# A change to a kernel

A Trainium2 kernel in raw Bass. Each change is traced through the code before it is run; then its result is given, and at the end why.

## The inputs

From the reference program:

~~~python
D_MODEL = 2048
BATCH = 1
SEQ = 256
DEPTH = 1
DEC_BATCH = 8
DEC_SEQ = 16
PAST_LEN = 256
CHUNK = 64
N_META = 16
H_ATT = 4
DQK_ATT = 128
DV_ATT = 256
H_M = 4
DQK_M = 128
DV_M = 256
D_FF = 4 * D_MODEL
N_BUCKETS = 32
MAX_DISTANCE = 128
Q_BLOCK = 128
M_BLOCK = 64
EPS = 1e-6
NEG = -1e30
ATT_QK = H_ATT * 2 * DQK_ATT
ATT_V = H_ATT * DV_ATT
M_QK = H_M * DQK_M
M_V = H_M * DV_M
N_IN = 2 * ATT_QK + ATT_V + 2 * M_QK + M_V + 2 * H_M + M_V
kernel_name = 'hymba_diffattn_mlstm_stream_step'
_drawn_inputs = setup_inputs
def setup_inputs(seed: int = 0) -> dict:
    key = jax.random.key(seed)
    ks = jax.random.split(key, 32)
    f32 = jnp.float32
    def nrm(k, shape, s):
        return s * jax.random.normal(k, shape, f32)
    return {
        'x_prompt': nrm(ks[0], (BATCH, SEQ, D_MODEL), 1.0),
        'x_sample': nrm(ks[1], (DEC_BATCH, DEC_SEQ, D_MODEL), 1.0),
        'cache_k': nrm(ks[2], (DEPTH, DEC_BATCH, PAST_LEN, H_ATT, 2 * DQK_ATT), 1.0),
        'cache_v': nrm(ks[3], (DEPTH, DEC_BATCH, PAST_LEN, H_ATT, DV_ATT), 1.0),
        'state_C': nrm(ks[4], (DEPTH, DEC_BATCH, H_M, DV_M, DQK_M), 1.0),
        'state_n': nrm(ks[5], (DEPTH, DEC_BATCH, H_M, DQK_M), 1.0),
        'state_m': nrm(ks[6], (DEPTH, DEC_BATCH, H_M), 1.0),
        'meta_tokens': nrm(ks[7], (N_META, D_MODEL), 1.0),
        'rel_bias': nrm(ks[8], (N_BUCKETS, H_ATT), 0.5),
        'norm1_g': 1.0 + nrm(ks[9], (DEPTH, D_MODEL), 0.02),
        'w_in': nrm(ks[10], (DEPTH, D_MODEL, N_IN), D_MODEL ** -0.5),
        'b_i': nrm(ks[11], (DEPTH, H_M), 0.1),
        'b_f': 3.0 + nrm(ks[12], (DEPTH, H_M), 0.1),
        'q_norm_g': 1.0 + nrm(ks[13], (DEPTH, DQK_ATT), 0.02),
        'k_norm_g': 1.0 + nrm(ks[14], (DEPTH, DQK_ATT), 0.02),
        'lambda_q1': nrm(ks[15], (DEPTH, DQK_ATT), 0.1),
        'lambda_k1': nrm(ks[16], (DEPTH, DQK_ATT), 0.1),
        'lambda_q2': nrm(ks[17], (DEPTH, DQK_ATT), 0.1),
        'lambda_k2': nrm(ks[18], (DEPTH, DQK_ATT), 0.1),
        'subln_g': 1.0 + nrm(ks[19], (DEPTH, DV_ATT), 0.02),
        'mnorm_g': 1.0 + nrm(ks[20], (DEPTH, M_V), 0.02),
        'w_out': nrm(ks[21], (DEPTH, D_MODEL, D_MODEL), D_MODEL ** -0.5),
        'norm2_g': 1.0 + nrm(ks[22], (DEPTH, D_MODEL), 0.02),
        'w_up': nrm(ks[23], (DEPTH, D_MODEL, D_FF), D_MODEL ** -0.5),
        'w_down': nrm(ks[24], (DEPTH, D_FF, D_MODEL), D_FF ** -0.5),
    }
def setup_inputs(seed=0):
    import zlib
    import numpy as np
    out = dict(_drawn_inputs(seed))
    spreads = {}
    factors = {'q_norm_g': 4.987, 'k_norm_g': 2.852, 'subln_g': 5.732, 'mnorm_g': 8.0, 'norm2_g': 3.436}
    for name, (base, spread) in spreads.items():
        noise = np.random.default_rng([zlib.crc32(name.encode()), seed]).standard_normal(out[name].shape)
        drawn = base * np.exp(spread * noise) if base else spread * noise
        out[name] = __import__('jax').numpy.asarray(drawn.astype(out[name].dtype))
    for name, factor in factors.items():
        out[name] = (out[name] * factor).astype(out[name].dtype)
    return out
~~~

## The kernel

This version passes the check below. Parts that the changes do not touch are left out, as marked.

~~~python
import math
from contextlib import ExitStack
import concourse.bass as bass
from concourse import mybir
P = 128
D = 2048
KT = D // P
SEQ, BD, TD, PAST, META = 256, 8, 16, 256, 16
CHUNK = 64
NH, DQ, DV = 4, 128, 256
DFF = 4 * D
NS = BD * TD
NPR = META + SEQ
TOK = NS + NPR
ROWS = (NS, P, P, NPR - 2 * P)
# ... lines 16 to 18 left out
TAIL = ROWS[3]
# ... lines 20 to 26 left out
BUCKETS, MAXDIST = 32, 128
# ... lines 28 to 75 left out
HEAD_AT = (("rows", 0), ("decay", 0), ("scores", 1), ("expo", 1), ("ksw", 1), ("weigh", 3), ("cn", 4),
# ... lines 77 to 80 left out
DVX, DVN = DV + 2, DV + 4
# ... lines 82 to 94 left out
    last = 4 * (T_HEADS - T_M) - 1
# ... lines 96 to 106 left out
    last = 4 * (T_OUT - T_HEADS - 1)
# ... lines 108 to 119 left out
Y_STARTS = (NPR, META, META + P)
# ... lines 121 to 135 left out
def plan_banks():
# ... lines 137 to 168 left out
    for _, what, h in HEAD_PLAN:
        if what == "rows":
            u.add(("kn", h), 0)
# ... lines 172 to 190 left out
def build(nc, x_prompt, x_sample, cache_k, cache_v, state_C, state_n, state_m, meta_tokens, rel_bias, norm1_g,
# ... lines 192 to 197 left out
    with ctx:
        def sb(name, shape, dt=F32, scope=None):
            return (scope or ctx).enter_context(nc.sbuf_tensor(name, shape, dt))
# ... lines 201 to 223 left out
        C_T = sb("C_T", [P, BD, DVX])
# ... lines 225 to 232 left out
        o_rows = sb("o_rows", [P, 2, DV])
        ocol = sb("ocol", [P, 2, 6])
        with ExitStack() as s:
            C_blk = sb("C_blk", [P, BD, DV], scope=s)
        n_sq = sb("n_sq", [P, 2, TOK])
        n_y = sb("n_y", [P, 2, TOK])
        n_t = sb("n_t", [P, TOK])
        g1_rows = sb("g1_rows", [KT, P])
        g1 = sb("g1", [P, KT])
        g2 = sb("g2", [P, KT])
        g_q = sb("g_q", [P, 1])
        g_k = sb("g_k", [P, 1])
        g_sub = sb("g_sub", [P, 2])
        g_m = sb("g_m", [P, NH * 2])
        m0 = sb("m0", [NH, BD])
        m_out = sb("m_out", [NH, BD + 1])
        cols = sb("cols", [P, 2, 4, NH])
        emcol = sb("emcol", [P, 3, NH])
        hc = sb("hc", [P, 9, 3])
        lamv = sb("lamv", [P, 4])
        lamp = sb("lamp", [P, 2])
        lame = sb("lame", [P, 2])
        nlam = sb("nlam", [P, 1])
        st4 = sb("st4", [P, 6, 4])
        y_sq = sb("y_sq", [P, 3, 4])
        y_st = sb("y_st", [P, 7, 3])
        gate_b = sb("gate_b", [NH, 2])
        relb = sb("relb", [NH * BUCKETS, 1])
        with ExitStack() as s:
            xn = sb("xn", [P, 4, D], scope=s)
            diag = sb("diag", [P, 4, P], scope=s)
            gw_raw = sb("gw_raw", [P, KT, 8], scope=s)
            gw = sb("gw", [P, (KT + 1) * GATE_W], F32R, scope=s)
            gw_hi, gw_lo = (gw[:, 0:KT * GATE_W].rearrange("p (k n) -> p k n", n=GATE_W)[:, :, at:at + 8] for at in (0, GATE_LO))
            rb_b = sb("rb_b", [NH * BUCKETS, P], scope=s)
            oh = sb("oh", [NH * BUCKETS, SPAN], scope=s)
            rb_rows = sb("rb_rows", [P, NH, SPAN], scope=s)
        with ExitStack() as s:
            kc = sb("kc", [P, 4, 2 * PAST], scope=s)
            vc = sb("vc", [P, 2, 2, NH * DV], scope=s)
            with ExitStack() as s_n:
                n_hi = sb("n_hi", [P, 2, 2, TOK], F32R, scope=s_n)
                n_lo = sb("n_lo", [P, 2, 2, TOK], F32R, scope=s_n)
            kT = sb("kT", [P, 8, PAST], scope=s)
            w_sb = sb("w_sb", [P, 2, KEYS], scope=s)
            w_new = sb("w_new", [P, 2, P], scope=s)
            wT = sb("wT", [P, 2, 3, P], scope=s)
            s_sb = sb("s_sb", [P, 2, KEYS], scope=s)
            bias_s = sb("bias_s", [P, KEYS], scope=s)
            bias_p = sb("bias_p", [P, NH, sum(QKEYS)], scope=s)
            smx = sb("smx", [P, 4, 2], scope=s)
            ko = sb("ko", [P, 2, 13, 32], scope=s)
            amask = s_sb
        with ExitStack() as s:
            cB = sb("cB", [P, NH, TOK], scope=s)
            gmask = sb("gmask", [P, 2, P], scope=s)
            bmask = sb("bmask", [P, BD], scope=s)
# ... lines 290 to 303 stand in the diff
            n_new = sb("n_new", [P, 9, NH], scope=s)
            n_out = sb("n_out", [9 * NH, P], scope=s)
        x2g_hi = sb("x2g_hi", [P, KT, TOK], F32R)
        x2g_lo = sb("x2g_lo", [P, KT, TOK], F32R)
        acc = [ctx.enter_context(nc.psum_tensor(f"acc{i}", [P, 512], F32)) for i in range(2)]
        ssb = ctx.enter_context(nc.psum_tensor("ssb", [P, 512], F32))
        bank = [ctx.enter_context(nc.psum_tensor(f"bank{i}", [P, 512], F32)) for i in range(5)]
        bank.append(ssb)
        raw_landed = [sem(f"raw_landed{i}") for i in range(4)]
        hi_ready, lo_ready, w_used = sem("hi_ready"), sem("lo_ready"), sem("w_used")
        acc_free = sem("acc_free")
        full = [sem(f"bank_full{i}") for i in range(6)]
        free = [sem(f"bank_free{i}") for i in range(6)]
        names = {}
        def S(name):
            if name not in names:
                names[name] = sem(name)
            return names[name]
        def fill(e, key):
            b, n = uses[key]
            if n:
                e.wait_ge(free[b], n)
            return bank[b]
        def filled(ins, key):
            ins.then_inc(full[uses[key][0]], 1)
        def take(e, key):
            b, n = uses[key]
            e.wait_ge(full[b], n + 1)
            return bank[b]
        def taken(ins, key):
            ins.then_inc(free[uses[key][0]], 1)
        def read_out(e, *keys):
            for key in keys:
                b, n = uses[key]
                e.wait_ge(free[b], n + 1)
        def done(e, *keys):
            for key in keys:
                b, n = uses[key]
                e.wait_ge(full[b], n + 1)
        block = ctx.enter_context(nc.Block())
        def w_source(w, krow, col):
            return w[bass.ds(krow, 8 * P), bass.ds(col, P)].rearrange("(k p) n -> p k n", p=P)
        def load_tile(e, pair, j, w, krow, col, behind=None):
            for half in range(2):
                slot = 2 * j + half
                if not (isinstance(pair, int) and pair == 0):
                    e.wait_ge(lo_ready, 8 * pair + 4 * j + 2 * half - 6)
                e.dma_start(raw[:, slot], w_source(w, krow + half * 8 * P, col)).then_inc(raw_landed[slot], 16)
                if behind:
                    behind(half)
        def load_rows(e, pair, j, w, krow, col, behind=None):
            for half in range(2):
                slot = 2 * j + half
                e.wait_ge(lo_ready, 8 * pair + 4 * j + 2 * half - 6)
                src = w[bass.ds(krow + half * 2 * P, 2 * P), bass.ds(col, 4 * P)]
                e.dma_start(raw[:, slot].rearrange("p (k c) n -> p k (c n)", k=2),
                            src.rearrange("(k p) n -> p k n", p=P)).then_inc(raw_landed[slot], 16)
                if behind:
                    behind(half)
        def split_hi(e, pair, j, after=None):
# ... lines 364 to 374 left out
        def split_lo(e, pair, j, after=None):
# ... lines 376 to 382 left out
        def mm_tile(e, pair, j, hi, lo, before=None, after=None, at=slice(0, TOK), used=None, each=None):
# ... lines 384 to 406 left out
        def mm_out(e, t, after=None):
# ... lines 408 to 422 left out
            def products(q, r):
# ... lines 424 to 427 left out
                out, rows = out_banks(half, c)[r][:], slice(Y_STARTS[r], Y_STARTS[r] + P)
                e.matmul(out, a_hi[:, k, rows], hi_w, start=k % 8 == 0, stop=False, skip_group_check=True)
                e.matmul(out, a_hi[:, k, rows], lo_w, start=False, stop=False, skip_group_check=True)
                last = e.matmul(out, a_lo[:, k, rows], hi_w, start=False, stop=k % 8 == 7, skip_group_check=True)
# ... lines 432 to 455 left out
        def mm_down(e, g, c2, half, tail=False):
            def products(kq, q, r):
# ... lines 458 to 461 left out
                out, rows = down_banks[half][r][:], slice(Y_STARTS[r], Y_STARTS[r] + P)
                e.matmul(out, a_hi[:, k, rows], hi_w, start=k == 0, stop=False, skip_group_check=True)
                e.matmul(out, a_hi[:, k, rows], lo_w, start=False, stop=False, skip_group_check=True)
                last = e.matmul(out, a_lo[:, k, rows], hi_w, start=False, stop=k == KT - 1, skip_group_check=True)
# ... lines 466 to 483 left out
        def _(e):
# ... lines 485 to 494 left out
            dma(xn[0:TAIL, 3, later], x_prompt[0, 2 * P - META:SEQ, later], "x_small")
# ... lines 496 to 557 left out
            dma(vp[2 * P:NPR], av_rows[0:TAIL, 3], "v_stored")
# ... lines 559 to 564 left out
            dma(cB[:], bass.AP(tensor=gate_rows.tensor, offset=0, ap=[[0, P], [TOK, NH], [1, TOK]]), "ml_in")
            dma(gmask[:], gate_mask.rearrange("m p t -> p m t"), "ml_in")
            dma(bmask[:], seq_of_row, "ml_in")
# ... lines 568 to 588 left out
            for h in range(NH):
# ... lines 590 to 593 left out
                for j in range(4):
                    rows = slice(32 * j, 32 * j + 32)
                    dma(C_prompt[0, 0, h, :, rows].rearrange("(a p) d -> p a d", p=32), C_pout[rows], "Cp_stored")
# ... lines 597 to 607 left out
            for g in range(4):
                for out, at, rows in ((kp, 0, NPR), (ks, 288, NS)):
                    dma(out.rearrange("t (j d) -> j t d", d=P)[:, :, 32 * g:32 * g + 32], new_keys[g, :, at:at + rows],
# ... lines 611 to 710 left out
        def _(e):
            e.preload_act_table_set("natural_log_exp_and_others")
            e.dma_start(g1_rows[:], norm1_g[0].rearrange("(k p) -> k p", p=P)).then_inc(S("g1_in"), 16)
            for c in range(4):
# ... lines 715 to 720 left out
                if c == 0:
                    e.wait_ge(S("tail_zero"), 1)
                    e.dma_start(xn[0:TAIL, 3, cs], x_prompt[0, 2 * P - META:SEQ, cs]).then_inc(S("x_in0"), 16)
# ... lines 724 to 747 left out
            def gate_work():
                for slot, what, n in GATE_PLAN:
                    yield slot
                    if what == "lam":
                        b = take(e, "lam")
                        taken(e.activation(lame[:], b[:, 0:2], ACT.Exp), "lam")
# ... lines 754 to 770 left out
            def n_square(u):
                cols = pair_cols(u)
# ... lines 773 to 776 left out
                e.activation(n_sq[:, :, cols], zt[:, 2 * u:2 * u + 2, cols], ACT.Square).then_inc(S("n_sq_made"), 1)
                e.wait_ge(S("n_sq_made"), u + 1)
                e.activation(n_hi[:, u % 2, :, cols], n_sq[:, :, cols], ACT.Copy).then_inc(S("n_squared"), 1)
            def qk_norm(t, q):
                u = t - T_AV
                cols = pair_cols(u)
                if q == 0 and u + 1 < 8:
                    n_square(u + 1)
                elif q == 2:
                    if u:
                        e.wait_ge(S("n_done"), u)
                    for x in range(2):
                        b = take(e, ("n", u, x))
                        taken(e.activation(n_mean[:, x, cols], b[:, cols], ACT.Identity, scale=1.0 / DQ,
                                           bias=eps_col[:, 0:1]), ("n", u, x))
                    read_out(e, ("n", u, 0), ("n", u, 1))
                    e.activation(n_root[:, :, cols], n_mean[:, :, cols], ACT.Ln).then_inc(S("n_logged"), 1)
# ... lines 794 to 796 left out
                    e.activation(n_y[:, :, cols], n_root[:, :, cols], ACT.Exp, scale=-0.5).then_inc(S("n_rooted"), 1)
                    e.wait_ge(S("n_rooted"), u + 1)
                    e.activation(n_root[:, :, cols], n_y[:, :, cols], ACT.Square).then_inc(S("n_y2"), 1)
# ... lines 800 to 802 left out
            def att_work():
                for slot, what, n in ATT_PLAN:
# ... lines 805 to 819 left out
                    elif what == "turn":
# ... lines 821 to 827 left out
                        if len(wide) < len(parts):
                            x = len(wide)
                            ins = e.activation(wT[0:TAIL, n % 2, x], w[0:TAIL, x * P:(x + 1) * P], ACT.Copy)
                        taken(ins, ("w", step))
# ... lines 832 to 837 left out
                    elif what == "oroot":
# ... lines 839 to 845 left out
                        taken(e.activation(o_rows[:, n % 2], o[:, 0:DV], ACT.Copy, scale=c[:, 5:6]), ("o", step))
                    elif what == "oturn":
# ... lines 848 to 860 left out
                        taken(ins, ("oT", step))
# ... lines 862 to 865 left out
            def head_work():
                for slot, what, h in HEAD_PLAN:
                    yield slot
                    vo = None if what in ("take", "state_blocks") else mvo[:, h % 2]
                    if what == "rows":
                        if h == 0:
                            e.wait_ge(S("swm_made"), 1)
                        for half in range(2):
# ... lines 874 to 876 left out
                            e.activation(v_rows[:, 0:3, half * P:half * P + P],
                                         b[:, 0:3 * P].rearrange("p (r n) -> p r n", n=P), ACT.Copy)
                            ins = e.activation(v_rows[0:TAIL, 3, half * P:half * P + P], b[0:TAIL, 3 * P:4 * P],
                                               ACT.Copy)
                            taken(ins, (f"vn{half}", h))
                    elif what == "expo":
                        e.wait_ge(S("expo_pre"), h + 1)
                        for lo, hi_, r, n in ((0, P, 0, P), (P, EXPO_LATE, 1, P),
                                              (EXPO_LATE + P - META, EXPO_TAIL, 2, P),
                                              (EXPO_TAIL + P - TAIL, EXPO_TAIL + P, 3, TAIL)):
                            last = e.activation(expo[0:n, lo:hi_], expo[0:n, lo:hi_], ACT.Exp,
                                                bias=cols[0:n, 0, r, h:h + 1])
# ... lines 889 to 907 left out
                    elif what == "hroot":
# ... lines 909 to 915 left out
                        for x in range(3):
                            b = take(e, ("num", x, h))
                            taken(e.activation(h_rows[:, x], b[:, 0:DV], ACT.Copy, scale=hc[:, 8, x:x + 1]),
# ... lines 919 to 989 left out
        def _(e):
            tt, ts, stt = e.tensor_tensor, e.tensor_scalar, e.scalar_tensor_tensor
# ... lines 992 to 997 left out
            taken(e.tensor_copy(g1[:], b[:, 0:KT]), "g1")
            read_out(e, "g1")
            def x_lo(ks):
                for k in ks:
                    b = take(e, ("xT", k))
                    e.wait_ge(S("x_hi_made"), k + 1)
                    taken(stt(a_lo[:, k], b[:, 0:TOK], g1[:, k:k + 1], a_hi[:, k].bitcast(F32), ALU.mult, ALU.subtract),
# ... lines 1005 to 1013 left out
            ts(st4[:, 1], st4[:, 0], 1.0 / D, EPS, ALU.mult, ALU.add).then_inc(S("x_mean"), 1)
# ... lines 1015 to 1019 left out
            ts(st4[:, 2], st4[:, 2], -0.5, 1.5, ALU.mult, ALU.add).then_inc(S("x_nwt"), 1)
# ... lines 1021 to 1024 left out
            for r in range(4):
                last = ts(diag[:, r], ident[:], st4[:, 3, r:r + 1], None, ALU.mult)
            last.then_inc(S("diag_made"), 1)
            b = take(e, "rstd")
            taken(e.tensor_copy(rstd_x[:], b[:, 0:TOK]), "rstd")
# ... lines 1030 to 1049 left out
            def gate(n):
                if n == 0:
# ... lines 1052 to 1055 left out
                    taken(tt(gate8[0:2 * NH], gate8[0:2 * NH], lf[0:2 * NH], ALU.add), "gates")
                    read_out(e, "gates")
                    e.wait_ge(S("params"), 16 * 20)
                elif n == 1:
                    step(ts(ipre[0:NH], gate8[0:NH], gate_b[:, 0:1], None, ALU.add))
                elif n == 3:
                    e.wait_ge(S("f_moved"), 16)
                    step(ts(fpre[0:NH], fpre[0:NH], gate_b[:, 1:2], None, ALU.add))
# ... lines 1064 to 1081 left out
                elif n == 11:
                    step(tt(per(swrow), per(arow), per(crow)[:, :, TD - 1:TD].to_broadcast([NH, BD, TD]), ALU.add))
                    step(ts(swrow[0:NH, 0:NPR], arow[0:NH, 0:NPR], crow[0:NH, NPR - 1:NPR], None, ALU.add))
                elif n == 12:
                    tt(iwrow[0:NH, 0:NS].rearrange("h (b t) -> h b t", t=TD), per(crow),
                       m0[:].rearrange("h (b o) -> h b o", o=1).to_broadcast([NH, BD, TD]),
# ... lines 1088 to 1090 left out
                elif n == 17:
                    b = take(e, "gcols")
                    cols16 = cols[:].rearrange("p a r h -> p (a r) h")
# ... lines 1094 to 1097 left out
                    e.tensor_copy(cols16[0:TAIL, 3], psum16[0:TAIL, 3])
                    taken(e.tensor_copy(cols16[0:TAIL, 7], psum16[0:TAIL, 7]), "gcols")
            def gate_work():
                for slot, what, n in GATE_PLAN:
# ... lines 1102 to 1104 left out
                    elif what == "lamp":
                        tt(lamp[:, 0:1], lamv[:, 0:1], lamv[:, 1:2], ALU.mult)
                        tt(lamp[:, 1:2], lamv[:, 2:3], lamv[:, 3:4], ALU.mult).then_inc(S("lam_prod"), 1)
                        e.tensor_copy(rb_b[:], relb[:].to_broadcast([NH * BUCKETS, P])).then_inc(S("rb_b_made"), 1)
# ... lines 1109 to 1112 left out
                    elif what == "rb":
                        for h in range(NH):
                            b = take(e, ("rb", h, n))
                            taken(ts(rb_rows[:, h, NPR * n:NPR * (n + 1)], b[:, 0:NPR], 1.0 / ATT_SCALE, None, ALU.mult),
# ... lines 1117 to 1144 left out
            def qk_norm(t, q):
                u = t - T_AV
                cols = pair_cols(u)
# ... lines 1148 to 1151 left out
                elif q == 3:
                    e.wait_ge(S("n_y2"), u + 1)
                    stt(n_root[:, :, cols], n_root[:, :, cols], -0.5, n_mean[:, :, cols], ALU.mult,
                        ALU.mult).then_inc(S("n_nwt"), 1)
                    e.wait_ge(S("n_nwt"), 2 * u + 1)
                    stt(n_y[:, :, cols], n_root[:, :, cols], 1.5, n_y[:, :, cols], ALU.add, ALU.mult).then_inc(S("n_nwt"), 1)
                    e.wait_ge(S("n_nwt"), 2 * u + 2)
                    pair = zt[:, 2 * u:2 * u + 2, cols]
                    stt(pair, pair, (g_q if u < 4 else g_k)[:, 0:1], n_y[:, :, cols], ALU.mult,
                        ALU.mult).then_inc(S("n_done"), 1)
            def n_low(u):
                cols = pair_cols(u)
# ... lines 1164 to 1166 left out
                tt(n_lo[:, u % 2, :, cols], n_sq[:, :, cols], n_hi[:, u % 2, :, cols].bitcast(F32),
                   ALU.subtract).then_inc(S("n_low"), 1)
            def take_av(n):
# ... lines 1170 to 1172 left out
                taken(e.tensor_copy(av_rows[0:TAIL, 3, cs], b[0:TAIL, 3 * P:4 * P]), ("av", n))
# ... lines 1174 to 1186 left out
            def scores(n, b):
# ... lines 1188 to 1194 left out
                for c in range(2):
# ... lines 1196 to 1198 left out
                    taken(ins, ("s", b, c))
                read_out(e, ("s", b, 0), ("s", b, 1))
                ts(smx[:, 1], smx[:, 0], -1.0, None, ALU.mult).then_inc(S("neg_max"), 1)
            def weights(n, b):
# ... lines 1203 to 1205 left out
                link(ts(smx[:, 3, 1:2], smx[:, 3, 1:2], nlam[:, 0:1], None, ALU.mult))
# ... lines 1207 to 1209 left out
                link(ts(ws, s_sb[:, 0, 0:nk], smx[:, 3, 0:1], None, ALU.mult))
# ... lines 1211 to 1228 left out
            def att_work():
                for slot, what, n in ATT_PLAN:
# ... lines 1231 to 1263 left out
                    elif what == "osum":
                        c = ocol[:, n % 2]
                        e.wait_ge(S("o_squared"), n + 1)
                        ts(c[:, 1:2], c[:, 0:1], 1.0 / DV, EPS, ALU.mult, ALU.add).then_inc(S("o_meaned"), 1)
                    elif what == "oroot":
# ... lines 1269 to 1271 left out
                        link(ts(c[:, 4:5], c[:, 4:5], -0.5 * (1.0 - LAM_INIT), 1.5 * (1.0 - LAM_INIT),
# ... lines 1273 to 1280 left out
                               at=LIVE if live_only(t) else slice(0, TOK))
                    else:
                        if i >= 10:
                            e.wait_ge(S(f"spilled{j}"), 16 * (i // 2 - 4))
                        scaled(t // 2, j, stage[:, j:j + 1], at=LIVE if live_only(t) else slice(0, TOK))
                elif T_OUT2 <= t and t % 2 and q == 3:
                    add_out(t)
            def add_out(t):
                half, c = out_at(t)
                if half == 0:
                    e.wait_ge(S(f"x_back{c}"), 32)
                else:
                    e.wait_ge(S("y_added"), 3 * c + 3)
                for r in range(3):
                    if r < 2:
                        e.wait_ge(S("y_summed"), 2 * (4 * half + c) + r + 1)
                    else:
                        tile_done(e, t // 2, 1)
                    y = y_rows[:, r, 4 * c * P:4 * (c + 1) * P]
                    tt(y, out_banks(half, c)[r][:], y, ALU.add).then_inc(S("y_added"), 1)
            def stream(first, last, side):
                for t in range(first, last):
                    def after(q):
                        tile_out(t, q)
                        side()
                        if T_OUT <= t < T_OUT2 and t % 2 and q == 1:
                            add_out(t)
                    split_lo(e, (t + 1) // 2, (t + 1) % 2, after=after)
                side.finish()
            stream(T_M, T_HEADS, side)
            def decay(h):
                if h:
                    done(e, ("num", 2, h - 1))
                c = cB[:, h]
                e.tensor_copy(C_T[:, :, DV:DVX], nT[:, :, h:h + 1].to_broadcast([P, BD, DVX - DV]))
                tt(expo[:, 0:P], c[:, SAMPLE], gmask[:, 1], ALU.add)
                tt(expo[:, P:2 * P - META], c[:, META:P], gmask[:, 0, META:P], ALU.add)
                e.tensor_copy(expo[:, 2 * P - META:EXPO_LATE], c[:, P:NPR])
                late = EXPO_LATE + P - META
                tt(expo[:, late:late + P], c[:, P:2 * P], gmask[:, 0], ALU.add)
                e.tensor_copy(expo[:, late + P:EXPO_TAIL], c[:, 2 * P:NPR])
                tt(expo[0:TAIL, EXPO_TAIL + P - TAIL:], c[0:TAIL, 2 * P:NPR], gmask[0:TAIL, 0, 0:TAIL],
                   ALU.add).then_inc(S("expo_pre"), 1)
                for x in range(2):
                    by_pair = lambda a: a.rearrange("p (j x t) -> p j x t", x=2, t=TD)[:, :, x]
                    ins = tt(q_iw[:, :, x, x * TD:(x + 1) * TD], by_pair(m1[:, h, SAMPLE]), by_pair(iwB[:, h]), ALU.mult)
                ins.then_inc(S("q_iw_made"), 1)
            def weigh(h):
                sx = take(e, ("sx", h))
                e.wait_ge(S("expo_exp"), h + 1)
                tt(expo[:, 0:128], expo[:, 0:128], sx[:, 0:128], ALU.mult)
                late, tail = expo[:, EXPO_LATE + P - META:EXPO_TAIL], expo[0:TAIL, EXPO_TAIL + P - TAIL:]
                tt(late, late, sx[:, 128:272], ALU.mult)
                taken(tt(tail, tail, sx[0:TAIL, 272:288], ALU.mult), ("sx", h))
                sy = take(e, ("sy", h))
                taken(tt(expo[:, P:EXPO_LATE], expo[:, P:EXPO_LATE], sy[:, META:NPR], ALU.mult), ("sy", h))
            def state_keys(h):
# ... lines 1338 to 1349 stand in the diff
                e.wait_ge(one_h, 9 * h + n)
            def h_mean(h):
                if h:
                    read_out(e, *[("num", x, h - 1) for x in range(3)])
                for x in range(3):
                    b = take(e, ("num", x, h))
                    ins = ts(hc[:, 1, x:x + 1], b[:, DV:DV + 1], -1.0, emcol[:, x, h:h + 1], ALU.mult, ALU.max)
                h_step(ins, h, 1)
                for x in range(3):
                    d = hc[:, 1, x:x + 1]
                    ins = tt(d, bank[uses["num", x, h][0]][:, DV:DV + 1], d, ALU.max)
                h_step(ins, h, 2)
                h_step(e.reciprocal(hc[:, 2], hc[:, 1]), h, 3)
                h_step(tt(hc[:, 3], hc[:, 2], hc[:, 2], ALU.mult), h, 4)
                e.wait_ge(S("h_squared"), h + 1)
                h_step(tt(hc[:, 3], hc[:, 3], hc[:, 0], ALU.mult), h, 5)
                ts(hc[:, 4], hc[:, 3], 1.0 / DV, EPS, ALU.mult, ALU.add).then_inc(S("h_meaned"), 1)
            def h_newton(h):
                e.wait_ge(S("h_rooted"), h + 1)
                h_step(tt(hc[:, 7], hc[:, 6], hc[:, 6], ALU.mult), h, 6)
                h_step(tt(hc[:, 7], hc[:, 7], hc[:, 4], ALU.mult), h, 7)
                h_step(ts(hc[:, 7], hc[:, 7], -0.5, 1.5, ALU.mult, ALU.add), h, 8)
                h_step(tt(hc[:, 7], hc[:, 7], hc[:, 6], ALU.mult), h, 9)
                tt(hc[:, 8], hc[:, 7], hc[:, 2], ALU.mult).then_inc(S("h_scaled"), 1)
            def new_state(h, i):
                b = take(e, ("cn", h, i))
                if i == 0:
                    e.wait_ge(S("C_in"), 32 * (h + 1))
                for half in range(2):
                    for x in range(2):
                        s_, at = 2 * i + x, (2 * half + x) * P
                        ins = stt(C_rows[:, s_, half], C_rows[:, s_, half],
                                  iwB[:, h, TD * s_ + TD - 1:TD * s_ + TD], b[:, at:at + P], ALU.mult, ALU.add)
                taken(ins, ("cn", h, i))
            def new_rest(h):
                b = take(e, ("cp", h))
                if h:
                    e.wait_ge(S("Cp_stored"), 64 * h)
                e.transpose(C_pout[:].rearrange("p a d -> p (a d)"), b[:, 0:DV]).then_inc(S("Cp_made"), 1)
                tt(n_new[:, 0:BD, h], nT[:, :, h], iwB[:, h, TD - 1::TD], ALU.mult).then_inc(S("n_decayed"), 1)
                e.wait_ge(S("n_decayed"), h + 1)
                tt(n_new[:, 0:BD, h], n_new[:, 0:BD, h], b[:, DVN:DVN + BD], ALU.add)
                taken(e.tensor_copy(n_new[:, BD, h:h + 1], b[:, DV:DV + 1]), ("cp", h))
            def enter():
                e.wait_ge(S("ml_in"), 16 * 5)
                done(e, ("o", STEPS[-1]))
                b = take(e, "nT")
                taken(e.tensor_copy(nT[:].rearrange("p b h -> p (b h)"), b[:, 0:BD * NH]), "nT")
                e.memset(v_rows[:, 3], 0.0).then_inc(S("pads_zero"), 1)
                e.memset(k_swp[:, 2], 0.0).then_inc(S("pads_zero"), 1)
                e.memset(expo[:, EXPO_TAIL:], 0.0).then_inc(S("pads_zero"), 1)
                e.wait_ge(S("pads_zero"), 3)
                e.memset(v_rows[:, 0:3, DV:DVX], 1.0)
# ... lines 1403 to 1409 stand in the diff
                read_out(e, "nT")
            def head_work():
                for slot, what, h in HEAD_PLAN:
                    yield slot
                    vo = None if what in ("take", "state_blocks") else mvo[:, h % 2]
                    if what == "enter":
                        enter()
                    elif what == "att_mix":
                        for k in range(4 * h, 4 * h + 4):
                            e.wait_ge(S("mix_hi_made"), k + 1)
                            tt(a_lo[:, k, LIVE], zt[:, k, LIVE], a_hi[:, k, LIVE].bitcast(F32),
                               ALU.subtract).then_inc(S("mix_lo_made"), 1)
                    elif what == "rows":
# ... lines 1423 to 1430 stand in the diff
                        weigh(h)
                    elif what == "hsum":
                        h_mean(h)
                    elif what == "hroot":
                        h_newton(h)
                    elif what == "ksw":
                        state_keys(h)
                    elif what == "take":
                        new_state(*h)
                    elif what == "state_blocks":
                        state_blocks(*h)
                    elif what == "cp":
                        new_rest(h)
                    elif what == "og":
                        e.wait_ge(S("og_step"), 3 * h + 3)
                        stt(vo[:, 2:4], vo[:, 2:4], 0.0, og_abs[:], ALU.min, ALU.subtract).then_inc(S("og_log"), 1)
                    elif what == "gate":
                        e.wait_ge(S("og_made"), h + 1)
                        for x in range(2):
                            b = take(e, ("hT", x, h))
                            ins = stt(m1[:, h + 4 * x, LIVE], b[:, LIVE], g_m[:, 2 * h + x:2 * h + x + 1],
                                      vo[:, 2 + x, LIVE], ALU.mult, ALU.mult)
                            taken(ins, ("hT", x, h))
                    elif what == "mix":
                        read_out(e, ("hT", 0, h), ("hT", 1, h))
                        for x in range(2):
                            k = 8 + 2 * h + x
                            e.wait_ge(S("mix_hi_made"), k + 1)
                            tt(a_lo[:, k, LIVE], m1[:, h + 4 * x, LIVE], a_hi[:, k, LIVE].bitcast(F32),
                               ALU.subtract).then_inc(S("mix_lo_made"), 1)
                    elif what == "nout":
                        b = take(e, "nout")
                        taken(e.tensor_copy(n_out[:], b[0:9 * NH, 0:P]), "nout")
            stream(T_HEADS, T_OUT2, Side(head_work()))
            e.wait_ge(S("Cp_stored"), 64 * NH)
            e.wait_ge(S("n_stored"), 32)
            def new_x(t, q):
                for k in x2_due(t, q):
                    e.wait_ge(S("x2_hi_made"), k + 1)
                    stt(x2g_lo[:, k, LIVE], x2_bank(k)[:, LIVE], g2[:, k:k + 1], x2g_hi[:, k, LIVE].bitcast(F32),
                        ALU.mult, ALU.subtract).then_inc(S("x2_lo_made"), 1)
            for t in range(T_OUT2, T_MLP):
                def after(q):
                    new_x(t, q)
                    tile_out(t, q)
                split_lo(e, (t + 1) // 2, (t + 1) % 2, after=after)
            def y_step(ins, n):
                ins.then_inc(S("y_step"), 1)
                e.wait_ge(S("y_step"), n)
            def first_up(q):
                new_x(T_MLP, q)
                if q == 2:
                    e.wait_ge(S("y_squared"), 12)
                    y_step(tt(y_sq[:, :, 0:2], y_sq[:, :, 0:2], y_sq[:, :, 2:4], ALU.add), 1)
                    y_step(tt(y_st[:, 0], y_sq[:, :, 0], y_sq[:, :, 1], ALU.add), 2)
                    ts(y_st[:, 2], y_st[:, 0], 1.0 / D, EPS, ALU.mult, ALU.add).then_inc(S("y_meaned"), 1)
                elif q == 3:
# ... lines 1488 to 1490 left out
                    y_step(ts(y_st[:, 5], y_st[:, 5], -0.5, 1.5, ALU.mult, ALU.add), 5)
                    y_step(tt(y_st[:, 6], y_st[:, 5], y_st[:, 4], ALU.mult), 6)
                    for r in range(3):
                        last = ts(n_y[:, 0, r * P:(r + 1) * P], ident[:], y_st[:, 6, r:r + 1], None, ALU.mult)
# ... lines 1495 to 1542 left out
        def _(e):
            def mm(out, lhsT, rhs, start, stop):
                return e.matmul(out, lhsT, rhs, start=start, stop=stop, skip_group_check=True)
# ... lines 1546 to 1561 left out
            def keep_busy(products):
                for n in range(products):
                    e.matmul(acc[1][:], ones[:], ones[:].rearrange("p (o n) -> p o n", o=1).to_broadcast([P, 4, P]),
# ... lines 1565 to 1577 left out
            for k in range(KT):
                w = gw[:, GATE_W * k:GATE_W * k + P]
                mm(gates[:, 0:TOK], w, a_hi[:, k], k == 0, False)
                last = mm(gates[:, 0:TOK], w, a_lo[:, k], False, k == KT - 1)
                if k == KT // 2 - 1:
                    e.wait_ge(S("diag_made"), 1)
                    b = fill(e, "rstd")
                    for r in range(4):
                        ins = mm(b[:, STARTS[r]:STARTS[r] + ROWS[r]], ones[:], diag[:, r, 0:ROWS[r]], True, True)
                    filled(ins, "rstd")
            filled(last, "gates")
            def gate_work():
                for slot, what, n in GATE_PLAN:
                    yield slot
                    if what == "lam":
                        e.wait_ge(S("lam_prod"), 1)
                        b = fill(e, "lam")
                        filled(mm(b[:, 0:2], ones[:], lamp[:], True, True), "lam")
                    elif what == "rb":
                        e.wait_ge(S("rb_b_made"), 1)
                        for h in range(NH):
                            rows = slice(BUCKETS * h, BUCKETS * (h + 1))
                            b = fill(e, ("rb", h, n))
                            filled(mm(b[:, 0:NPR], rb_b[rows], oh[rows, NPR * n:NPR * (n + 1)], True, True), ("rb", h, n))
# ... lines 1602 to 1618 left out
            def qk_sums(t, q):
# ... lines 1620 to 1622 left out
                elif q == 1:
# ... lines 1624 to 1626 left out
                    for x in range(2):
                        b, cols = fill(e, ("n", u, x)), pair_cols(u)
                        mm(b[:, cols], ones_r[:], n_hi[:, u % 2, x, cols], True, False)
                        filled(mm(b[:, cols], ones_r[:], n_lo[:, u % 2, x, cols], False, True), ("n", u, x))
# ... lines 1631 to 1640 left out
            def scores(n, b):
                if is_stream(b):
                    e.wait_ge(S("blocks_turned"), 4 * b + 4)
                for c in range(2):
                    s_ = fill(e, ("s", b, c))
                    if is_stream(b):
                        q0 = NPR + b * TD
                        for h in range(NH):
# ... lines 1649 to 1651 left out
                            mm(out[:, 0:PAST], q, kT[:, hc], True, True)
                            last = mm(out[:, PAST:KEYS], q, zt[:, 8 + hc, q0:q0 + TD], True, True)
                    else:
                        _, h, i = b
                        hc, q0 = 2 * h + c, META + i * P
                        last = mm(s_[:, 0:QKEYS[i]], zt[:, hc, q0:q0 + P], zt[:, 8 + hc, 0:QKEYS[i]], True, True)
# ... lines 1658 to 1665 left out
            def out(n, b):
# ... lines 1667 to 1669 left out
                if is_stream(b):
                    e.wait_ge(S(f"vc_in{b % 2}"), 64 * (b // 2 + 1))
                    for x, (at, width) in enumerate(parts):
                        for h in range(NH):
                            cs = slice(h * DV, (h + 1) * DV)
                            v = av_rows[:, 0, cs] if at is None else vc[:, b % 2, x, cs]
                            last = mm(o[32 * h:32 * h + 32, 0:DV], wT[:, n % 2, x, 32 * h:32 * h + 32], v,
                                      x == 0, x == 2)
                else:
                    _, h, i = b
                    for x, (at, width) in enumerate(parts):
                        last = mm(o[:, 0:DV], wT[0:width, n % 2, x], av_rows[0:width, 1 + x, h * DV:(h + 1) * DV],
                                  x == 0, x == len(parts) - 1)
                filled(last, ("o", b))
            def turn_out(n, b):
                read_out(e, ("o", b))
                turn(("oT", b), [(half * P, o_rows[:, n % 2, half * P:(half + 1) * P]) for half in range(2)])
            def att_work():
                for slot, what, n in ATT_PLAN:
                    yield slot
                    if what == "av":
                        turn_av(n)
                    elif what == "scores":
                        e.wait_ge(S("n_done"), 8)
                        scores(n, STEPS[n])
                    elif what == "turn":
                        turn_weights(n, STEPS[n])
                    elif what == "out":
                        out(n, STEPS[n])
                    elif what == "oturn":
                        turn_out(n, STEPS[n])
            side = Side(att_work())
            for t in range(T_M, T_HEADS):
                mm_tile(e, t // 2, t % 2, a_hi, a_lo, at=LIVE if live_only(t) else slice(0, TOK), after=lambda q: side())
            side.finish()
            def numerators(h):
                read_out(e, ("vn0", h), ("vn1", h), ("sx", h), ("sy", h))
                e.wait_ge(S("states_turned"), 4 * h + 4)
                e.wait_ge(S("q_iw_made"), h + 1)
                s_cols, late, tail = expo[:, 0:P], EXPO_LATE, EXPO_TAIL
                b = fill(e, ("num", 0, h))
                mm(b[:, 0:DVX], s_cols, v_rows[:, 0], True, False)
                for x in range(2):
                    for j in range(4):
                        ins = mm(b[32 * j:32 * j + 32, 0:DVX], q_iw[:, j, x], C_T[:, 2 * j + x], False, x == 1)
                filled(ins, ("num", 0, h))
                b = fill(e, ("num", 1, h))
                mm(b[:, 0:DVX], expo[:, P:2 * P], v_rows[:, 1], True, False)
                filled(mm(b[:, 0:DVX], expo[:, late:late + P], v_rows[:, 2], False, True), ("num", 1, h))
                b = fill(e, ("num", 2, h))
                mm(b[:, 0:DVX], expo[:, 2 * P:3 * P], v_rows[:, 1], True, False)
                mm(b[:, 0:DVX], expo[:, late + P:late + 2 * P], v_rows[:, 2], False, False)
                filled(mm(b[:, 0:DVX], expo[:, tail:tail + P], v_rows[:, 3], False, True), ("num", 2, h))
            def turn_heads(h):
                read_out(e, *[("num", x, h) for x in range(3)])
                for x in range(2):
                    turn(("hT", x, h), [(at, h_rows[:, r, x * P:(x + 1) * P])
                                        for r, at in enumerate((NPR, META, META + P))])
            def new_state(h):
                e.wait_ge(S("k_sw_made"), h + 1)
                banks = [fill(e, ("cn", h, i)) for i in range(4)]
                for half in range(2):
# ... lines 1732 to 1745 stand in the diff
                    yield slot
                    if what == "enter":
                        e.wait_ge(acc_free, T_M + 8)
                        e.wait_ge(S("ml_in"), 16 * 5)
                        turn("nT", [(0, n_in[:])])
                    elif what == "rows":
                        e.wait_ge(S(f"mv_in{h % 2}"), 16 * (h // 2 + 1))
                        turn_rows(("kn", h), m1[:, 4 + h])
                        for x in range(2):
                            turn_rows((f"vn{x}", h), mvo[:, h % 2, x])
                    elif what == "scores":
                        q, k = m1[:, h], m1[:, 4 + h]
                        b = fill(e, ("sx", h))
                        mm(b[:, 0:128], k[:, SAMPLE], q[:, SAMPLE], True, True)
                        mm(b[:, 128:272], k[:, 128:256], q[:, 128:272], True, True)
                        filled(mm(b[0:TAIL, 272:288], k[:, 256:272], q[:, 256:272], True, True), ("sx", h))
                        b = fill(e, ("sy", h))
                        filled(mm(b[:, META:NPR], k[:, 0:128], q[:, META:272], True, True), ("sy", h))
                    elif what == "num":
                        numerators(h)
                    elif what == "cn":
                        new_state(h)
                    elif what == "cp":
                        new_rest(h)
                    elif what == "hturn":
                        turn_heads(h)
                    elif what == "nout":
                        read_out(e, ("cp", NH - 1))
                        b = fill(e, "nout")
                        filled(e.transpose(b[0:9 * NH, 0:P], n_new[:].rearrange("p b h -> p (b h)"), ident[:]), "nout")
            side = Side(head_work())
            for t in range(T_HEADS, T_OUT):
                mm_tile(e, t // 2, t % 2, a_hi, a_lo, at=LIVE if live_only(t) else slice(0, TOK), after=lambda q: side())
            for t in range(T_OUT, T_OUT2):
                mm_out(e, t, after=lambda t, q: side())
            side.finish()
            def new_x(t, q):
                for k in x2_due(t, q):
                    e.wait_ge(S("y_added"), Y_OUT // 2 + 3 * (k // 4) + 3)
                    if k % 4 == 3:
                        e.wait_ge(S("x2_lo_made"), k - 2 if k < KT - 1 else 12)
                    for r in range(3):
                        last = e.transpose(x2_bank(k)[:, Y_STARTS[r]:Y_STARTS[r] + P], y_rows[:, r, k * P:(k + 1) * P],
                                           ident[:])
                    last.then_inc(S("x2_turned"), 1)
            for t in range(T_OUT2, T_MLP):
                mm_out(e, t, after=new_x)
            def spread_rstd(q):
                if q == 1:
                    e.wait_ge(S("y_diag_made"), 1)
                    for r in range(3):
                        last = mm(bank[0][:, Y_STARTS[r]:Y_STARTS[r] + P], ones[:], n_y[:, 0, r * P:(r + 1) * P], True, True)
                    last.then_inc(S("rstd2_spread"), 1)
            x2_there = lambda k: e.wait_ge(S("x2_lo_made"), k + 1)
            def up_pair(g, i, afters=(None, None), first=False):
                for j in range(2):
# ... lines 1802 to 1859 left out
    given.update(onehot=bucket_onehot(), attn_mask=prompt_mask(), gate_mask=mlstm_masks(),
                 stream_mask=stream_of_row())
# ... lines 1862 to 1869 left out
~~~

## The check

Each version is built for the chip and then run in the instruction-level simulator with its race detector on. The run must end, and the outputs must be finite and agree with the reference within bounds. A version can fail by a data race, a semaphore race, a deadlock, NaN or inf, wrong values, a read of memory that it has not written, or a refusal by the build. The simulator fills memory that was never written with NaN and refuses most reads of bytes that still belong to an earlier tile.

## Change 1, to the kernel above

~~~diff
--- before.py
+++ after.py
@@ -290,14 +290,16 @@
             n_in = sb("n_in", [BD * NH, P], scope=s)
             mvo = sb("mvo", [P, 2, 4, TOK], scope=s)
             og_abs = sb("og_abs", [P, 2, TOK], scope=s)
-            k_rows = sb("k_rows", [P, 4, P], scope=s)
+            k_rows = sb("k_rows", [P, P], scope=s)
+            v_rows = sb("v_rows", [P, 4, DVX], scope=s)
             iwB = sb("iwB", [P, NH, NS], scope=s)
-            v_rows = sb("v_rows", [P, 4, DVX], scope=s)
             h_rows = sb("h_rows", [P, 3, DV], scope=s)
-            k_sw = sb("k_sw", [P, BD, P], scope=s)
+            k_sw = sb("k_sw", [P, 2, P], scope=s)
             expo = sb("expo", [P, 6 * P], scope=s)
             q_iw = sb("q_iw", [P, BD // 2, 2, 2 * TD], scope=s)
             swm = sb("swm", [P, NH, BD], scope=s)
+            bpair = sb("bpair", [P, 6], scope=s)
+            swp = sb("swp", [P, NH, 2], scope=s)
             k_swp = sb("k_swp", [P, 3, P], scope=s)
             C_pout = sb("C_pout", [P, DV // 32, 32], scope=s)
             nT = sb("nT", [P, BD, NH], scope=s)
@@ -1338,12 +1340,9 @@
                 read_out(e, ("kn", h))
                 if h:
                     done(e, ("cp", h - 1))
-                tt(k_sw[:], k_rows[:, 0:1].to_broadcast([P, BD, P]),
-                   swm[:, h].rearrange("p (s o) -> p s o", o=1).to_broadcast([P, BD, P]), ALU.mult)
-                for r in range(2):
-                    ts(k_swp[:, r], k_rows[:, r + 1], cols[:, 1, r + 1, h:h + 1], None, ALU.mult)
-                ts(k_swp[0:TAIL, 2], k_rows[0:TAIL, 3], cols[0:TAIL, 1, 3, h:h + 1], None,
-                   ALU.mult).then_inc(S("k_sw_made"), 1)
+                for x in range(2):
+                    ins = ts(k_sw[:, x], k_rows[:], swp[:, h, x:x + 1], None, ALU.mult)
+                ins.then_inc(S("k_sw_made"), 1)
             one_h = S("h_step")
             def h_step(ins, h, n):
                 ins.then_inc(one_h, 1)
@@ -1403,7 +1402,12 @@
                 e.memset(v_rows[0:TAIL, 3, DV:DVX], 1.0)
                 e.memset(q_iw[:], 0.0)
                 e.memset(expo[:, EXPO_LATE:EXPO_LATE + P - META], 0.0)
+                tt(bpair[:, 0:4], bmask[:, 0:4], bmask[:, 4:8], ALU.add).then_inc(S("seq_paired"), 1)
+                e.wait_ge(S("seq_paired"), 1)
+                tt(bpair[:, 4:6], bpair[:, 0:2], bpair[:, 2:4], ALU.add).then_inc(S("seq_paired"), 1)
+                e.wait_ge(S("seq_paired"), 2)
                 for h in range(NH):
+                    ts(swp[:, h], bpair[:, 4:6], cols[:, 1, 0, h:h + 1], None, ALU.mult)
                     last = ts(swm[:, h], bmask[:], cols[:, 1, 0, h:h + 1], None, ALU.mult)
                 last.then_inc(S("swm_made"), 1)
                 e.wait_ge(S("swm_made"), 1)
@@ -1423,8 +1427,11 @@
                         b = take(e, ("kn", h))
                         if h:
                             done(e, ("cp", h - 1))
-                        e.tensor_copy(k_rows[:, 0:3], b[:, 0:3 * P].rearrange("p (r n) -> p r n", n=P))
-                        taken(e.tensor_copy(k_rows[0:TAIL, 3], b[0:TAIL, 3 * P:4 * P]), ("kn", h))
+                        e.tensor_copy(k_rows[:], b[:, 0:P])
+                        for r in range(2):
+                            ts(k_swp[:, r], b[:, (r + 1) * P:(r + 2) * P], cols[:, 1, r + 1, h:h + 1], None, ALU.mult)
+                        taken(ts(k_swp[0:TAIL, 2], b[0:TAIL, 3 * P:4 * P], cols[0:TAIL, 1, 3, h:h + 1], None, ALU.mult),
+                              ("kn", h))
                     elif what == "decay":
                         decay(h)
                     elif what == "weigh":
@@ -1732,14 +1739,14 @@
                     for i in range(4):
                         rows = slice(32 * i, 32 * i + 32)
                         last = mm(banks[i][:, 2 * half * P:2 * (half + 1) * P], v_rows[rows, 0, half * P:(half + 1) * P],
-                                  k_sw[rows, 2 * i:2 * i + 2].rearrange("p s d -> p (s d)"), True, True)
+                                  k_sw[rows].rearrange("p s d -> p (s d)"), True, True)
                         if half:
                             filled(last, ("cn", h, i))
             def new_rest(h):
                 b = fill(e, ("cp", h))
                 for r in range(1, 4):
                     mm(b[:, 0:DVX], k_swp[:, r - 1], v_rows[:, r], r == 1, r == 3)
-                last = mm(b[:, DVN:DVN + BD], k_rows[:, 0], swm[:, h], False, True)
+                last = mm(b[:, DVN:DVN + BD], k_rows[:], swm[:, h], False, True)
                 filled(last, ("cp", h))
             def head_work():
                 for slot, what, h in HEAD_PLAN:
~~~

### Trace

1. The hunks in order.
   - Declarations: `k_rows` shrinks from [P,4,P] to [P,P], and `k_sw` from [P,8,P] to [P,2,P]. `v_rows` moves ahead of `iwB`. `bpair` [P,6] and `swp` [P,4,2] are new.
   - `state_keys`: the broadcast product and three `k_swp` writes go. Two `ts` into `k_sw[:, x]` remain, the second incrementing `k_sw_made`.
   - `enter`: two adds build `bpair` under the new semaphore `seq_paired`, and one `ts` per head fills `swp`.
   - DVE "rows": `k_rows` takes block 0 of the `kn` bank. `k_swp` is made straight from PSUM, and the last write carries `taken`.
   - PE: `new_state` reads `k_sw[rows]`, and `new_rest` reads `k_rows[:]`.

2. Addresses. `nc.sbuf_tensor` scopes overlay the attention scope, so a shifted buffer may meet a live one. Offsets from the scope base, in bytes per partition:
   - Attention scope: `kc` 0–8192, `vc` 8192–24576, `kT` 24576–32768, with the smaller buffers above.
   - Head scope, unchanged part: `cB` 0–6400, `gmask` to 7424, `bmask` to 7456, `n_in` to 7968, `mvo` to 20768, `og_abs` to 23968.
   - Before: `k_rows` to 26016, `iwB` to 28064, `v_rows` to 32192.
   - After: `k_rows` to 24480, `v_rows` to 28608, `iwB` to 30656, `h_rows` to 33728, `k_sw` to 34752, `expo` to 37824, `q_iw` to 38848, `swm` to 38976, `bpair` and `swp` to about 39040, `k_swp` to about 40576, `C_pout` to about 41600, and `n_out` ends near 42400 (46928 before).
   The total shrinks, so space is no question.

3. Does a DMA-filled buffer land on different live data? Three `ml_in` loads are printed (`cB`, `gmask`, `bmask`), and the wait is for five; `n_in` and `iwB` are presumably the others. `iwB` lay wholly in `kT` before and lies wholly in `kT` after. Without the move of `v_rows` it would start at 24480 and overlap the last 96 bytes of `vc`. The move avoids that. The guard ahead of these DMAs is left out; the victim buffer is the same one, at different head columns of it. `n_in` and `mvo` do not move.

4. `v_rows` now covers 24480–28608, the end of `vc` and part of `kT`. Its first writer is the memset in `enter`, after `done(e, ("o", STEPS[-1]))`. The last attention output matmul completes after all earlier PE readers, since the Trainium skill's TensorE page says matmuls start and complete in program order. ACT writes `v_rows` only after `swm_made`. `k_rows`, `k_sw`, `expo`, `bpair`, `swp` and `k_swp` are first written by DVE in or after `enter`. `h_rows` is written after a `num` bank fills, later still. The overlay with attention closes.

5. The next overlay: `x2g_hi` is 16·400·4 = 25600 bytes at the same base, and `x2g_lo` covers 25600–51200. `v_rows` now partly meets `x2g_hi` at k=15, where before it met only `x2g_lo`. Its PE readers (`num`, `cn`, `cp`) precede the `x2_turned` transposes on PE, and x2 values derive from those transposes. The DMA-read buffers `C_pout` and `n_out` remain under `x2g_lo`, written by DVE after `e.wait_ge(S("Cp_stored"), 64 * NH)` and `e.wait_ge(S("n_stored"), 32)`. No new exposure follows.

6. Mask algebra. In `new_state`, rows 32i..32i+31 belong to sequences 2i and 2i+1. `bpair[:, c]` for c=0..3 is sequence mod 4 equal to c. Columns 4 and 5 add 0+2 and 1+3, giving sequence parity. Row 0 (sequence 0): columns 4,5 = 1,0. Row 16 (sequence 1): 0,1. Row 80 (sequence 5): `bmask[5]` goes to column 1, then column 5. Row 127 (sequence 7): column 3, then column 5.
   For i=0, `k_sw[0:32]` holds sequences 0 and 1; for i=3, sequences 6 and 7. Within each block these equal the old `k_sw[rows, 2*i:2*i+2]`, with zero for the opposite sequence. The shape is 32 by 256 both times, so the output width 2·128 still matches.

7. Are the small same-engine dependencies fenced? The skill's VectorE page says a same-engine read after write can be stale without a wait. The first add increments `seq_paired` to 1 and is waited; the second reads columns 0..3, writes 4..5, raises it to 2 and is waited. Only DVE increments it, once per wait, so neither wait has a second source. The `swp` writes precede `last`, the h=3 `swm` write, whose `swm_made` is waited at once. `bmask` has arrived through `ml_in` ≥ 80. `state_keys` therefore reads finished `swp`.

8. `k_swp` now changes earlier, in "rows". Could `cp` of the previous head still read it?
   - h=0: no earlier reader; the memset of `k_swp[:, 2]` is fenced by `pads_zero` ≥ 3 in `enter`.
   - h=1: `done(e, ("cp", h - 1))` stands before the first write, and `filled(last, ("cp", h))` is on the last matmul of `new_rest`, after all three `k_swp` readers.
   - h=3: the same against head 2.
   The write-after-read closes at that `done`.

9. Does PE see the new `k_swp` before `cp`? DVE writes it in "rows", then in "ksw" `k_sw_made` rises to h+1 on a later instruction of the same FIFO engine. `new_state` waits `k_sw_made` ≥ h+1. The order of "cn" before "cp" in `HEAD_AT` is partly left out, but `new_rest` never had a wait of its own for `k_swp`, and its producer has only moved earlier. The increment also still covers `k_sw`, because it sits on x=1.

10. `k_rows` is read by `state_keys` after `read_out(e, ("kn", h))`. That increment is now on the `k_swp` tail write, which follows the copy into `k_rows`; three more instructions lie between. It also releases the PSUM bank only after all four reads, so no early reuse occurs.
    `k_sw` is overwritten for h=1 after `cp` of h=0; its `cn` reader is the subject of the unchanged `done`.

11. Operand legality. The new `ts` reads one fp32 tensor from PSUM, with a `[P,1]` scalar from SBUF, and writes SBUF: one PSUM tensor input, allowed for VectorE. Slices are 128–256, 256–384 and, for 16 partitions, 384–400...512 inside one 512-column bank. The tail writes `k_swp[0:16, 2]`; rows 16–127 remain zero. `cols[0:16, 1, 3]` was filled by the `cols16[0:TAIL, 7]` copy, and r=1,2 were already read under the same name. The products have the same factors as before, so values do not move.

12. Lost rows: `k_rows` blocks 1 to 3 were read only by the removed `k_swp` lines among those printed; `new_rest` used block 0. `k_rows[:]` as a 128×128 stationary operand gives the same `DVN` columns, with `swm` retained. One extra semaphore is created; the full number of names cannot be formed from printed lines.

13. Weighing. No fault follows from any step. The riskiest new access is the early `k_swp` write in "rows" against the previous head's `cp` matmuls, closed by `done(e, ("cp", h - 1))`. The shifted `iwB` is second: it stays within the `kT` bytes as before. The forecast is that the version passes.

Verdict before the run: it passes the check (chance of passing: 90 in 100).

### Result

The version passed the check.

## Why change 1 passed

A near version failed with a data race:

~~~text
RaceCondition: Single-core race (core 0)
WRITE(iwB) without proper synchronization with prior op WRITE(vc) that updates vc_in1 to 208, but this WRITE only waited on vc_in1 >= 192. Both are SDMA packets (numbered per (queue, engine) ring, over the whole run, in the order their producers registered them): prior is packets on SWDGE queue 0 (qPoolDynamic) engines 0,1,2,3,4,5,6,7,8,9,10,11,12,13,14,15 (#92 on engine 0); current is packets on SWDGE queue 0 (qPoolDynamic) engines 0,1,2,3,4,5,6,7,8,9,10,11,12,13,14,15 (#100 on engine 0): the two DMAs spray these bytes over their engines differently (or the simulator does not know which engin [cut]
[cut]
~~~

From that version to this one:

~~~diff
--- before.py
+++ after.py
@@ -292,6 +292,6 @@
             og_abs = sb("og_abs", [P, 2, TOK], scope=s)
             k_rows = sb("k_rows", [P, P], scope=s)
+            v_rows = sb("v_rows", [P, 4, DVX], scope=s)
             iwB = sb("iwB", [P, NH, NS], scope=s)
-            v_rows = sb("v_rows", [P, 4, DVX], scope=s)
             h_rows = sb("h_rows", [P, 3, DV], scope=s)
             k_sw = sb("k_sw", [P, 2, P], scope=s)
~~~

The easiest break is in addresses. `k_rows` loses 1536 bytes per partition, so what directly follows it starts 1536 bytes lower over the attention scope's bytes. `vc` occupies bytes 8192 to 24576 of that scope, and the shrunk `k_rows` ends at 24480. The line `v_rows = sb("v_rows", [P, 4, DVX], scope=s)`, now placed before `iwB`, fills 24480 to 28608. `iwB` then lies at 28608 to 30656, wholly over `kT`.

In the near version `iwB` stood first, at 24480 to 26528, on the last 96 bytes of `vc`. Those bytes belong to slot 1. `iwB` is filled by a DMA; the message says it waited only for `vc_in1 >= 192`, while a prior `vc` load raises that semaphore to 208. The message decides the case: two DMAs write shared bytes without a sufficient wait.

`v_rows`, which compute engines write, may lie there. Its first writes follow `done(e, ("o", STEPS[-1]))`, and ACT waits for `swm_made`. PE had already waited `64 * (b // 2 + 1)` on the loads, 256 for the last slot 1 block.

The early `k_swp` write is kept right by `done(e, ("cp", h - 1))`, and the parity sums by the two `seq_paired` waits.

On a chip. No chip run of this version is shown, and a pass in the simulator leaves that open.

The trace in hindsight. The forecast was right. Step 3 decided it: it found the 96-byte overlap with `vc` and the move that avoids it, which is the near version's race; step 4 closed `v_rows`.

Step 10 is false in "three more instructions lie between": between the `k_rows` copy and the `k_swp` tail write stand two `ts`. Step 11 is false in "384–400": `b[0:TAIL, 3 * P:4 * P]` reads columns 384 to 512 on 16 partitions. Neither changes the finding.

Step 3 rested on the left-out `iwB` load and its guard over `kT`, step 9 on the partly left-out `HEAD_AT`, and step 12 on an uncounted number of semaphores. The pass settles those three for the simulator.

To carry over. When a buffer shrinks in a scope that overlays an earlier one, recompute the byte ranges of the DMA-filled buffers behind it and check each DMA's waits against the last load of whatever it now covers.
